# A change to a kernel

A Trainium2 kernel in Tile. Each change is traced through the code before it is run; then its result is given, and at the end why.

## The inputs

From the reference program:

~~~python
D_MODEL = 1024
BATCH = 1
SEQ = 1024
DEPTH = 2
N_MIXERS = 2
N_HGRN_LAYERS = (DEPTH + 1) // 2
N_ATTN_LAYERS = DEPTH // 2
HGRN_EXPAND = 128
HGRN_HEADS = D_MODEL // HGRN_EXPAND
HGRN_KEY_DIM = HGRN_EXPAND
HGRN_VAL_DIM = D_MODEL // HGRN_HEADS
HGRN_QK_WIDTH = HGRN_HEADS * HGRN_KEY_DIM
HGRN_V_WIDTH = HGRN_HEADS * HGRN_VAL_DIM
HGRN_IN_WIDTH = 2 * HGRN_QK_WIDTH + 2 * HGRN_V_WIDTH
HGRN_CHUNK = 64
ATTN_HEAD_DIM = 128
DILATED_GROUPS = ((128, 1), (512, 4), (2048, 16))
HEADS_PER_GROUP = 4
N_GROUPS = len(DILATED_GROUPS)
ATTN_HEADS = HEADS_PER_GROUP * N_GROUPS
ATTN_WIDTH = ATTN_HEADS * ATTN_HEAD_DIM
ROPE_THETA = 10000.0
D_FF = ((8 * D_MODEL // 3 + 255) // 256) * 256
NORM_EPS = 1e-6
kernel_name = "hgrn2_dilated_swa_interleaved_trunk"
_drawn_inputs = setup_inputs
def setup_inputs(seed: int = 0) -> dict:
    key = jax.random.key(seed)
    ks = jax.random.split(key, 13)
    f32 = jnp.float32
    def dense(k, shape, fan_in):
        return jax.random.normal(k, shape, f32) * (fan_in ** -0.5)
    def gain(k, shape):
        return 1.0 + 0.02 * jax.random.normal(k, shape, f32)
    return {
        "x": jax.random.normal(ks[0], (BATCH, SEQ, D_MODEL), f32),
        "norm_mix": gain(ks[1], (DEPTH, D_MODEL)),
        "norm_ffn": gain(ks[2], (DEPTH, D_MODEL)),
        "hgrn_w_in": dense(ks[3], (N_HGRN_LAYERS, D_MODEL, HGRN_IN_WIDTH), D_MODEL),
        "hgrn_lb_logits": 0.5 * jax.random.normal(ks[4], (DEPTH + 1, HGRN_QK_WIDTH), f32),
        "hgrn_out_norm": gain(ks[5], (N_HGRN_LAYERS, HGRN_VAL_DIM)),
        "hgrn_w_out": dense(ks[6], (N_HGRN_LAYERS, HGRN_V_WIDTH, D_MODEL), HGRN_V_WIDTH),
        "attn_w_qkv": dense(ks[7], (N_ATTN_LAYERS, D_MODEL, 3 * ATTN_WIDTH), D_MODEL),
        "attn_w_out": dense(ks[8], (N_ATTN_LAYERS, ATTN_WIDTH, D_MODEL), ATTN_WIDTH),
        "ffn_w_in": dense(ks[9], (DEPTH, D_MODEL, 2 * D_FF), D_MODEL),
        "ffn_w_down": dense(ks[10], (DEPTH, D_FF, D_MODEL), D_FF),
        "final_norm": gain(ks[11], (D_MODEL,)),
    }
def setup_inputs(seed=0):
    import zlib
    import numpy as np
    out = dict(_drawn_inputs(seed))
    spreads = {}
    factors = {'norm_mix': 3.075, 'norm_ffn': 2.955, 'hgrn_out_norm': 3.924, 'final_norm': 2.826}
    for name, (base, spread) in spreads.items():
        noise = np.random.default_rng([zlib.crc32(name.encode()), seed]).standard_normal(out[name].shape)
        drawn = base * np.exp(spread * noise) if base else spread * noise
        out[name] = __import__('jax').numpy.asarray(drawn.astype(out[name].dtype))
    for name, factor in factors.items():
        out[name] = (out[name] * factor).astype(out[name].dtype)
    return out
~~~

## The kernel

This version passes the check below.

~~~python
import math
from contextlib import ExitStack
import concourse.bass as bass
import concourse.tile as tile
from concourse import mybir
from concourse._compat import with_exitstack
F32 = mybir.dt.float32
F32R = mybir.dt.float32r
U8 = mybir.dt.uint8
AF = mybir.ActivationFunctionType
ALU = mybir.AluOpType
AX = mybir.AxisListType
P = 128
T = 1024
D = 1024
KT = D // P
H = 8
NH = 12
DFF = 2816
NF = DFF // P
FBLOCKS = (7, 8, 7)
FULL = ((0, 512), (512, 1024))
XCUTS = (FULL, ((0, 1024),))
KEEP = 2
LAST = (((0, 512),), ((512, 768),), ((768, 1024),))
STAGES = (1, 4, 16)
NMASK = 3 * len(STAGES) + 1
EPS = 1e-6
NEG = -1e38
SCALE = P ** -0.5
C_GAIN, C_FINAL, C_OUT, C_LB, C_N = 0, 32, 40, 41, 65
K_ID, K_BAND, K_DIAG, K_COS, K_SIN, K_LM = 0, 128, 384, 512, 1536, 2560
K_N = K_LM + NMASK * P
@with_exitstack
def trunk_kernel(ctx, tc, x, cols, consts, w_in, w_hout, w_qkv, w_aout, w_ffn, w_down, out):
    nc = tc.nc
    cp = ctx.enter_context(tc.tile_pool(name="cp", bufs=1))
    gp = ctx.enter_context(tc.tile_pool(name="gp", bufs=1))
    sp = ctx.enter_context(tc.tile_pool(name="sp", bufs=8))
    pmm = ctx.enter_context(tc.tile_pool(name="pmm", bufs=4, space=bass.MemoryType.PSUM))
    pax = ctx.enter_context(tc.tile_pool(name="pax", bufs=4, space=bass.MemoryType.PSUM))
    dp = ctx.enter_context(tc.tile_pool(name="dp", bufs=1, space=bass.MemoryType.DRAM))
    slots = {"wr": 2, "wx": 2, "wh": 3, "wl": 3, "ws": 4, "va": 16, "vb": 12, "vc": 8}
    def big(tag, name, dt=F32):
        return gp.tile([P, T], dt, tag=tag, name=name, bufs=slots[tag])
    def small(name, n):
        return sp.tile([P, n], F32, tag=f"s{n}", name=name, bufs=2 if n > 8 else 8)
    def mmps(name):
        return pmm.tile([P, 512], F32, tag="mm", name=name)
    def axps(name):
        return pax.tile([P, 512], F32, tag="ax", name=name)
    def hs(hh):
        return slice(hh * 512, hh * 512 + 512)
    def cs(c):
        return slice(c * P, c * P + P)
    def load_raw(src, n, name, tag="wr"):
        raw = big(tag, f"r_{name}")
        nc.sync.dma_start(raw[:, 0:n], src)
        return raw
    col = cp.tile([P, C_N], F32, name="col")
    xt = []
    early = {}
    for k in range(KT):
        t = big("vc", f"x{k}")
        if k == 0:
            nc.sync.dma_start(col[:], cols)
            early["f0"] = big("wr", "r_f0")
            nc.sync.dma_start(early["f0"][:, 0:256], w_in[H][:, 0:256])
        for a, b in XCUTS[k > 0]:
            nc.sync.dma_start(t[:, a:b], x[k][:, a:b])
        xt.append(t)
        if k == 0:
            nc.sync.dma_start(early["f0"][:, 256:D], w_in[H][:, 256:D])
        if k == 2:
            early["q0"] = load_raw(w_in[0], D, "q0")
    kon = cp.tile([P, K_COS], F32, name="kon")
    nc.sync.dma_start(kon[:], consts[:, 0:K_COS])
    ident = kon[:, K_ID:K_ID + P]
    band = kon[:, K_BAND:K_BAND + 2 * P]
    diag64 = kon[:, K_DIAG:K_DIAG + P]
    ones = cp.tile([P, P], F32, name="ones")
    nc.vector.memset(ones[:], 1.0)
    onesr = cp.tile([P, P], F32R, name="onesr")
    nc.vector.tensor_copy(onesr[:], ones[:])
    half = cp.tile([P, 8], F32, name="half")
    nc.vector.memset(half[:], -0.5)
    def split_w(src, n, name, cuts=()):
        hi = big("wh", f"h_{name}", F32R)
        lo = big("wl", f"l_{name}", F32R)
        for a, b in zip((0, *cuts), (*cuts, n)):
            nc.scalar.copy(hi[:, a:b], src[:, a:b])
            nc.vector.tensor_sub(lo[:, a:b], src[:, a:b], hi[:, a:b].bitcast(F32))
        return hi, lo
    def load_w(src, n, name, tag="wr"):
        raw = early.pop(name, None)
        if raw is None:
            raw = load_raw(src, n, name, tag)
        return split_w(raw[:, 0:n], n, name, (256,) if name == "f0" else ())
    def mm3(ps, whi, wlo, off, vs, first=True, last=True, cols=FULL):
        n = len(vs)
        for i, (vh, vl) in enumerate(vs):
            wh = whi[:, off + i * P:off + i * P + P]
            wl = wlo[:, off + i * P:off + i * P + P]
            for p, (a, b) in zip(ps, cols):
                nc.tensor.matmul(p[:, 0:b - a], wh, vh[:, a:b], start=(first and i == 0), stop=False)
                nc.tensor.matmul(p[:, 0:b - a], wh, vl[:, a:b], start=False, stop=False)
            for p, (a, b) in zip(ps, cols):
                nc.tensor.matmul(p[:, 0:b - a], wl, vh[:, a:b], start=False, stop=(last and i == n - 1))
    done_ps = {}
    def unit(src, vs, name):
        if name in done_ps:
            return done_ps.pop(name)
        whi, wlo = load_w(src, len(vs) * P, name)
        ps = [mmps(f"p_{name}_{hh}") for hh in range(2)]
        mm3(ps, whi, wlo, 0, vs)
        return ps
    def split(src, tag, name, scale=None, cuts=((0, T),)):
        hi = big(tag, f"{name}h", F32R)
        lo = big(tag, f"{name}l", F32R)
        for a, b in cuts:
            if scale is None:
                nc.scalar.copy(hi[:, a:b], src[:, a:b])
                nc.vector.tensor_sub(lo[:, a:b], src[:, a:b], hi[:, a:b].bitcast(F32))
            else:
                nc.scalar.activation(hi[:, a:b], src[:, a:b], AF.Copy, scale=scale)
                nc.vector.scalar_tensor_tensor(lo[:, a:b], src[:, a:b], scale, hi[:, a:b].bitcast(F32), ALU.mult, ALU.subtract)
        return hi, lo
    def rstd_cols(sumsq, n, width, name):
        ms = small(f"ms_{name}", 8)
        for o, s in sumsq:
            nc.vector.tensor_scalar(ms[:, o:o + s.shape[1]], s, 1.0 / width, EPS, ALU.mult, ALU.add)
        r = small(f"rs_{name}", 8)
        nc.gpsimd.tensor_tensor(r[:, 0:n], ms[:, 0:n], half[:, 0:n], op=ALU.pow)
        return r
    class Norm:
        def __init__(self, name, tag="ws"):
            self.name = name
            self.acc = big(tag, f"acc_{name}")
            self.begun = set()
        def add(self, h, k, lo=0, hi=T):
            for a in range(lo, hi, 512):
                b = min(a + 512, hi)
                first = a not in self.begun
                self.begun.add(a)
                if first:
                    nc.scalar.activation(self.acc[:, a:b], h[:, a:b], AF.Square)
                    continue
                sq = axps(f"sq_{self.name}{k}{a}")
                nc.scalar.activation(sq[:, 0:b - a], h[:, a:b], AF.Square)
                nc.vector.tensor_add(self.acc[:, a:b], self.acc[:, a:b], sq[:, 0:b - a])
        def sums(self, lo, hi):
            n = (hi - lo) // P
            ps = axps(f"nm_{self.name}{lo}")
            for c in range(n):
                nc.tensor.matmul(ps[:, cs(c)], self.acc[:, lo + c * P:lo + c * P + P], ones[:], start=True, stop=True)
            return ps[:, 0:n * P].rearrange("p (c n) -> p c n", c=n)[:, :, 0]
        def spread(self, r, o, n, key):
            ps = axps(f"rt_{self.name}{key}")
            for c in range(n):
                nc.tensor.transpose(ps[:, cs(c)], r[:, o + c:o + c + 1].to_broadcast([P, P]), ident)
            return ps
        def begin(self):
            self.r = rstd_cols([(4 * hh, self.sums(512 * hh, 512 * hh + 512)) for hh in range(2)], 8, D, self.name)
        def finish(self, tag):
            rb = big(tag, f"rb_{self.name}")
            for hh in range(2):
                nc.scalar.copy(rb[:, hs(hh)], self.spread(self.r, 4 * hh, 4, hh)[:])
            return rb
        def finish_part(self, lo, hi):
            r = rstd_cols([(0, self.sums(lo, hi))], (hi - lo) // P, D, f"{self.name}{lo}")
            return self.spread(r, 0, (hi - lo) // P, lo)
    def gain(i, k):
        return col[:, C_GAIN + i * 8 + k:C_GAIN + i * 8 + k + 1]
    v = [split(xt[k], "va", f"v0_{k}", gain(0, k), XCUTS[k > 0]) for k in range(KT)]
    for j, n in ((H, "f0"), (0, "q0")):
        done_ps[n] = unit(w_in[j], v, n)
    nm = Norm("n0")
    for k in range(KT):
        nm.add(xt[k], k)
    with tc.high_priority():
        nm.begin()
        rb = nm.finish("vb")
    lm = cp.tile([P, NMASK, 2, P], U8, name="lm")
    for i0 in range(0, NMASK, 8):
        n = min(8, NMASK - i0)
        lmf = big("ws", f"lmf{i0}")
        nc.sync.dma_start(lmf[:, 0:n * P], consts[:, K_LM + i0 * P:K_LM + (i0 + n) * P])
        for r in range(2):
            nc.vector.tensor_copy(lm[:, i0:i0 + n, r, :], lmf[:, 0:n * P].rearrange("p (i t) -> p i t", i=n))
    lg = col[:, C_LB:C_LB + 24]
    mx = small("lbm", 8)
    nc.vector.tensor_max(mx[:], lg[:, 0:8], lg[:, 8:16])
    nc.vector.tensor_max(mx[:], mx[:], lg[:, 16:24])
    ex = small("lbe", 24)
    for r in range(3):
        nc.vector.tensor_sub(ex[:, 8 * r:8 * r + 8], lg[:, 8 * r:8 * r + 8], mx[:])
    nc.scalar.activation(ex[:], ex[:], AF.Exp)
    den = small("lbd", 8)
    nc.vector.tensor_add(den[:], ex[:, 0:8], ex[:, 8:16])
    nc.vector.tensor_add(den[:], den[:], ex[:, 16:24])
    nc.vector.reciprocal(den[:], den[:])
    lb = cp.tile([P, 8], F32, name="lb")
    nc.vector.tensor_mul(lb[:], ex[:, 0:8], den[:])
    omlb = cp.tile([P, 8], F32, name="omlb")
    nc.vector.tensor_scalar(omlb[:], lb[:], -1.0, 1.0, ALU.mult, ALU.add)
    def scaled(ps, tag, name):
        t = big(tag, name)
        for hh in range(2):
            nc.vector.tensor_mul(t[:, hs(hh)], ps[hh][:], rb[:, hs(hh)])
        return t
    def gated(j, base, name):
        t = scaled(unit(w_in[base + j], v, f"{name}{j}"), "vc", f"{name}{j}")
        sg = big("wx", f"s{name}{j}")
        nc.scalar.activation(sg[:], t[:], AF.Sigmoid)
        nc.vector.tensor_mul(t[:], t[:], sg[:])
        return t
    def hgrn_fq(j):
        f = scaled(unit(w_in[H + j], v, f"f{j}"), "vc", f"f{j}")
        nc.scalar.activation(f[:], f[:], AF.Sigmoid)
        nc.vector.tensor_scalar(f[:], f[:], omlb[:, j:j + 1], lb[:, j:j + 1], ALU.mult, ALU.add)
        kk = big("vc", f"kk{j}")
        nc.vector.tensor_scalar(kk[:], f[:], -1.0, 1.0, ALU.mult, ALU.add)
        return f, kk, gated(j, 0, "q")
    def hgrn_ig(j):
        vt = scaled(unit(w_in[2 * H + j], v, f"i{j}"), "wx", f"i{j}")
        return vt, gated(j, 3 * H, "g")
    def column_sums(ps, src, hi, lo):
        nc.scalar.copy(hi, src)
        nc.vector.tensor_sub(lo, src, hi.bitcast(F32))
        nc.tensor.matmul(ps, onesr[:], hi, start=True, stop=False)
        nc.tensor.matmul(ps, onesr[:], lo, start=False, stop=True)
    def hgrn_scores(j, f, kk, q):
        at = big("ws", f"at{j}")
        qp = big("ws", f"qp{j}")
        tl = big("ws", f"tl{j}")
        for hh in range(2):
            h0 = hh * 512
            ps = axps(f"dg{j}{hh}")
            pr = big("vb", f"pr{j}{hh}", F32R)
            nc.gpsimd.tensor_mul(qp[:, hs(hh)], q[:, hs(hh)], kk[:, hs(hh)])
            column_sums(ps[:], qp[:, hs(hh)], pr[:, 0:512], pr[:, 512:T])
            nc.vector.tensor_mul(
                at[:, hs(hh)].rearrange("p (c t) -> p c t", c=4),
                ps.rearrange("p (c t) -> p c t", c=4),
                ident.unsqueeze(1).to_broadcast([P, 4, P]),
            )
            nc.vector.tensor_mul(qp[:, hs(hh)], q[:, hs(hh)], f[:, hs(hh)])
        def blocks(ap, n, m):
            return ap.rearrange("p (g b m) -> p g b m", b=n, m=m)
        space = iter([(tl, 0), (f, 0), (f, 256)])
        tot = f[:]
        for si, m in enumerate(STAGES):
            base, at0 = next(space)
            ng = T // (4 * m)
            tt_all = base[:, at0:at0 + 3 * ng].rearrange("p (g b) -> p g b", b=3)
            nxt = base[:, at0 + 3 * ng:at0 + 4 * ng]
            for hh in range(2):
                n2 = ng // 2
                gs = slice(hh * n2, hh * n2 + n2)
                mb = big("vb", f"mb{j}_{m}_{hh}")
                tv = tot.rearrange("p (g b) -> p g b", b=4)[:, gs, :]
                tt = tt_all[:, gs, :]
                qv = blocks(qp[:, hs(hh)], 4, m)
                kv = blocks(kk[:, hs(hh)], 4, m)
                mv = blocks(mb[:, 0:768], 6, m)
                nc.scalar.copy(mv[:, :, 0:3, :], qv[:, :, 1:4, :])
                nc.vector.tensor_mul(mv[:, :, 3:5, :], qv[:, :, 2:4, :], tv[:, :, 1:3].unsqueeze(3).to_broadcast([P, n2, 2, m]))
                nc.vector.tensor_mul(mv[:, :, 5, :], mv[:, :, 4, :], tv[:, :, 1:2].to_broadcast([P, n2, m]))
                pss = []
                if m == 1:
                    xp = big("vb", f"xp{j}_{hh}")
                    yh = big("vb", f"yh{j}_{hh}", F32R)
                    yl = big("vb", f"yl{j}_{hh}", F32R)
                    xv = blocks(xp[:, 0:768], 6, m)
                    for a, n in ((0, 3), (3, 2), (5, 1)):
                        nc.gpsimd.tensor_mul(xv[:, :, a:a + n, :], mv[:, :, a:a + n, :], kv[:, :, 0:n, :])
                for b in range(2):
                    ps = axps(f"lv{j}_{m}_{hh}_{b}")
                    pss.append(ps)
                    if m == 1:
                        sl = slice(b * 384, b * 384 + 384)
                        column_sums(ps[:, 0:384], xp[:, sl], yh[:, sl], yl[:, sl])
                        continue
                    for c in range(2):
                        c4 = 2 * b + c
                        nc.tensor.matmul(ps[:, c * 192:c * 192 + 192], kk[:, hh * 512 + c4 * P:hh * 512 + c4 * P + P], mb[:, c4 * 192:c4 * 192 + 192], start=True, stop=True)
                nc.vector.tensor_mul(tt[:, :, 1], tv[:, :, 2], tv[:, :, 3])
                nc.vector.tensor_mul(tt[:, :, 0], tv[:, :, 1], tt[:, :, 1])
                nc.vector.tensor_mul(nxt[:, gs], tv[:, :, 0], tt[:, :, 0])
                t0 = tv[:, :, 0:1].to_broadcast([P, n2, m])
                nc.vector.tensor_mul(qv[:, :, 1, :], qv[:, :, 1, :], t0)
                nc.vector.tensor_mul(qv[:, :, 2, :], mv[:, :, 3, :], t0)
                nc.vector.tensor_mul(qv[:, :, 3, :], mv[:, :, 5, :], t0)
                nc.vector.tensor_mul(kv[:, :, 0:2, :], kv[:, :, 0:2, :], tt[:, :, 0:2].unsqueeze(3).to_broadcast([P, n2, 2, m]))
                nc.vector.tensor_mul(kv[:, :, 2, :], kv[:, :, 2, :], tv[:, :, 3:4].to_broadcast([P, n2, m]))
                for b in range(2):
                    av = blocks(at[:, hh * 512 + b * 256:hh * 512 + b * 256 + 256], 4, m)
                    pv = blocks(pss[b][:, 0:384], 6, m)
                    for d, s0 in ((1, 0), (2, 3), (3, 5)):
                        mk = blocks(lm[:, 3 * si + d - 1].rearrange("p r t -> p (r t)"), 4, m)
                        nc.vector.copy_predicated(av[:, :, d:4, :], mk[:, :, d:4, :], pv[:, :, s0:s0 + 4 - d, :])
            tot = nxt
        tv = tot.rearrange("p (g b) -> p g b", b=2)
        nxt = f[:, 320:328]
        for hh in range(2):
            ps = axps(f"lw{j}_{hh}")
            for c in range(4):
                s = slice(hh * 512 + c * P, hh * 512 + c * P + P)
                nc.tensor.matmul(ps[:, cs(c)], kk[:, s], qp[:, s], start=True, stop=True)
            kv = blocks(kk[:, hs(hh)], 2, 64)
            qv = blocks(qp[:, hs(hh)], 2, 64)
            gs = slice(4 * hh, 4 * hh + 4)
            nc.vector.tensor_mul(kv[:, :, 0, :], kv[:, :, 0, :], tv[:, gs, 1:2].to_broadcast([P, 4, 64]))
            nc.vector.tensor_mul(qv[:, :, 1, :], qv[:, :, 1, :], tv[:, gs, 0:1].to_broadcast([P, 4, 64]))
            nc.vector.tensor_mul(nxt[:, gs], tv[:, gs, 0], tv[:, gs, 1])
            nc.vector.copy_predicated(
                at[:, hs(hh)].rearrange("p (c t) -> p c t", c=4),
                lm[:, NMASK - 1, 0].unsqueeze(1).to_broadcast([P, 4, P]),
                ps.rearrange("p (c t) -> p c t", c=4),
            )
        tot = nxt
        return kk, qp, at, tot
    def hgrn_state(j, kk, qp, at, tot, vt):
        vv = big("ws", f"vv{j}")
        for hh in range(2):
            ps = axps(f"vp{j}{hh}")
            for c in range(4):
                nc.tensor.transpose(ps[:, cs(c)], vt[:, hh * 512 + c * P:hh * 512 + c * P + P], ident)
            nc.scalar.copy(vv[:, hs(hh)], ps[:])
        kst = big("vb", f"kst{j}")
        sst = big("vb", f"sst{j}")
        for hh in range(2):
            ps = axps(f"kp{j}{hh}")
            n = 4 - hh
            for c in range(n):
                nc.tensor.transpose(ps[:, cs(c)], kk[:, hh * 512 + c * P:hh * 512 + c * P + P], ident)
            nc.scalar.copy(kst[:, hh * 512:hh * 512 + n * P], ps[:, 0:n * P])
        for hh in range(2):
            ps = axps(f"kv{j}{hh}")
            for c4 in range(4 - hh):
                c = hh * 4 + c4
                nc.tensor.matmul(ps[:, cs(c4)], kst[:, cs(c)], vv[:, cs(c)], start=True, stop=True)
                if c == 0:
                    nc.vector.tensor_copy(sst[:, cs(1)], ps[:, cs(0)])
                else:
                    nc.vector.scalar_tensor_tensor(sst[:, cs(c + 1)], sst[:, cs(c)], tot[:, c:c + 1], ps[:, cs(c4)], ALU.mult, ALU.add)
        on = big("ws", f"on{j}")
        for hh in range(2):
            ps = axps(f"op{j}{hh}")
            for c4 in range(4):
                c = hh * 4 + c4
                nc.tensor.matmul(ps[:, cs(c4)], at[:, cs(c)], vv[:, cs(c)], start=True, stop=(c == 0))
                if c:
                    nc.tensor.matmul(ps[:, cs(c4)], qp[:, cs(c)], sst[:, cs(c)], start=False, stop=True)
            oh = on[:, hs(hh)]
            nc.scalar.activation(oh, ps[:], AF.Square)
            ss = small(f"oss{j}{hh}", 4)
            nc.vector.reduce_sum(ss[:], oh.rearrange("p (c v) -> p c v", c=4), axis=AX.X)
            r = rstd_cols([(0, ss[:])], 4, P, f"o{j}{hh}")
            nc.vector.tensor_mul(
                oh.rearrange("p (c v) -> p c v", c=4),
                ps.rearrange("p (c v) -> p c v", c=4),
                r[:, 0:4].unsqueeze(2).to_broadcast([P, 4, P]),
            )
        return on
    def hgrn_tail(j, on, g):
        o = big("vb", f"o{j}")
        for hh in range(2):
            pt = axps(f"ot{j}{hh}")
            for c in range(4):
                nc.tensor.transpose(pt[:, cs(c)], on[:, hh * 512 + c * P:hh * 512 + c * P + P], ident)
            nc.vector.scalar_tensor_tensor(o[:, hs(hh)], pt[:], col[:, C_OUT:C_OUT + 1], g[:, hs(hh)], ALU.mult, ALU.mult)
        return o
    os_ = []
    pend = None
    for j in range(H):
        f, kk, q = hgrn_fq(j)
        if pend is not None:
            os_.append(hgrn_tail(*pend))
        if j == H - 1:
            vt = scaled(unit(w_in[2 * H + j], v, f"i{j}"), "wx", f"i{j}")
            sc = hgrn_scores(j, f, kk, q)
            g = gated(j, 3 * H, "g")
        else:
            vt, g = hgrn_ig(j)
            sc = hgrn_scores(j, f, kk, q)
        pend = (j, hgrn_state(j, *sc, vt), g)
    os_.append(hgrn_tail(*pend))
    ov = [split(os_[j], "va", f"ov{j}") for j in range(H)]
    hd = [dp.tile([KT, P, T], F32, name=f"hd{i}") for i in range(3)]
    OPS = ("b11", "b21", "t2", "t1", "t3", "b22", "t4")
    DORDER = [d for kk in range(4) for d in (kk, kk + 4)]
    def add_res(ps, h, k, nrm, spill, gi, name):
        for hh in range(2):
            nc.vector.tensor_add(h[:, hs(hh)], ps[hh][:], h[:, hs(hh)])
        hg = big("vc", f"{name}g{k}")
        nc.scalar.mul(hg[:], h[:], gain(gi, k))
        nrm.add(h, k)
        nc.sync.dma_start(spill[k], h[:])
        return hg
    def ffn_operands(kk, top, bot, tags, name):
        o = {n: big(tags[i], f"{name}{n}_{kk}", F32R) for i, n in enumerate(OPS)}
        def put(n, src):
            hi, lo = o[n][:, 0:512], o[n][:, 512:T]
            nc.scalar.copy(hi, src)
            nc.vector.tensor_sub(lo, src, hi.bitcast(F32))
        a = big("vc", f"{name}ta{kk}")
        b = big("vc", f"{name}tb{kk}")
        t1, t2, t3, t4 = a[:, 0:512], a[:, 512:T], b[:, 0:512], b[:, 512:T]
        put("b11", top[:, hs(0)])
        put("b21", bot[:, hs(0)])
        nc.vector.tensor_sub(t1, top[:, hs(1)], top[:, hs(0)])
        nc.vector.tensor_sub(t2, bot[:, hs(1)], t1)
        put("t2", t2)
        put("t1", t1)
        nc.gpsimd.tensor_sub(t3, bot[:, hs(1)], top[:, hs(1)])
        put("t3", t3)
        put("b22", bot[:, hs(1)])
        nc.gpsimd.tensor_sub(t4, bot[:, hs(0)], t2)
        put("t4", t4)
        return o
    def product(pool, w, off, ops, n, name):
        ps = pool(f"p{n}_{name}")
        whi, wlo = w
        for kk in range(4):
            wh = whi[:, off + kk * P:off + kk * P + P]
            wl = wlo[:, off + kk * P:off + kk * P + P]
            bh, bl = ops[kk][n][:, 0:512], ops[kk][n][:, 512:T]
            nc.tensor.matmul(ps[:], wh, bh, start=(kk == 0), stop=False)
            nc.tensor.matmul(ps[:], wh, bl, start=False, stop=False)
            nc.tensor.matmul(ps[:], wl, bh, start=False, stop=(kk == 3))
        return ps[:]
    w_head = {}
    def ffn_w_head(l, f):
        nm = f"{l}_{f}"
        ga = load_raw(w_ffn[l, f], D, f"fg{nm}")
        up = load_raw(w_ffn[l, NF + f], D, f"fu{nm}", "wx")
        wa = split_w(ga[:], T, f"fa{nm}")
        s12 = big("vb", f"s12{nm}")
        nc.vector.tensor_add(s12[:, 512:T], up[:, 0:512], up[:, 512:T])
        nc.vector.tensor_sub(s12[:, 0:512], s12[:, 512:T], ga[:, 0:512])
        w12 = split_w(s12[:], T, f"fb{nm}")
        return ga, up, s12, wa, w12
    def ffn_in(l, ops, nrm, act):
        for f in range(NF):
            nm = f"{l}_{f}"
            ga, up, s12, wa, w12 = w_head.pop(l) if f == 0 else ffn_w_head(l, f)
            s34 = big(("va", "vb")[l], f"s34{nm}")
            nc.vector.tensor_sub(s34[:, 0:512], ga[:, 0:512], up[:, 0:512])
            nc.vector.tensor_sub(s34[:, 512:T], ga[:, 512:T], s12[:, 0:512])
            w34 = split_w(s34[:], T, f"fc{nm}")
            w22 = split_w(up[:, 512:T], 512, f"fd{nm}")
            t = big("vc", f"t{nm}")
            z = big("vc", f"z{nm}")
            g = big("vc", f"g{nm}")
            u = big("vc", f"u{nm}")
            s1, u2, s5, u3 = t[:, 0:512], t[:, 512:T], z[:, 0:512], z[:, 512:T]
            nc.scalar.copy(s1, product(mmps, wa, 0, ops, "b11", nm))
            nc.vector.tensor_add(g[:, hs(0)], product(axps, wa, 512, ops, "b21", nm), s1)
            if f == 0:
                nrm.begin()
            nc.vector.tensor_add(u2, product(mmps, w12, 0, ops, "t2", nm), s1)
            nc.scalar.copy(s5, product(axps, w12, 512, ops, "t1", nm))
            nc.vector.tensor_add(s1, u2, s5)
            nc.vector.tensor_add(u3, product(mmps, w34, 0, ops, "t3", nm), u2)
            nc.vector.tensor_add(u[:, hs(1)], u3, s5)
            nc.vector.tensor_add(g[:, hs(1)], product(axps, w34, 512, ops, "b22", nm), s1)
            nc.vector.tensor_add(u[:, hs(0)], product(mmps, w22, 0, ops, "t4", nm), u3)
            if f == 0:
                rb = nrm.finish("vc")
            nc.vector.tensor_mul(g[:], g[:], rb[:])
            nc.scalar.activation(g[:], g[:], AF.Silu)
            nc.vector.tensor_mul(u[:], u[:], rb[:])
            nc.vector.tensor_mul(g[:], g[:], u[:])
            nc.sync.dma_start(act[f], g[:])
    def ffn_down(l, act, spill, done):
        h = []
        for d in range(KT):
            t = big("vc", f"h{l}_{d}")
            nc.sync.dma_start(t[:], spill[d])
            h.append(t)
        f0 = 0
        for bi, nf in enumerate(FBLOCKS):
            n = nf * P
            acts = []
            for i in range(nf):
                tags = ("va", "va") if bi == 1 else (("vb", "vb") if i < 6 else ("ws", "ws"))
                st = big("wx", f"st{l}_{f0 + i}")
                nc.sync.dma_start(st[:], act[f0 + i])
                acts.append(split(st, tags[0], f"ac{l}_{f0 + i}"))
            last = bi == len(FBLOCKS) - 1
            kept = {}
            for pi, part in enumerate(LAST if last and l == 1 else (FULL,)):
                seq = range(KT) if pi % 2 == 0 else range(KT - 1, -1, -1)
                for d in seq:
                    o = f0 * D + d * n
                    nm = f"fw{l}_{bi}_{d}_{part[0][0]}"
                    if d in kept:
                        whi, wlo = kept.pop(d)
                    else:
                        whi, wlo = load_w(w_down[l][:, o:o + n], n, nm, "wx" if last and d % 2 else "wr")
                    if d in seq[-KEEP:]:
                        kept[d] = whi, wlo
                    ps = [mmps(f"p{nm}_{i}") for i in range(len(part))]
                    mm3(ps, whi, wlo, 0, acts, cols=part)
                    for i, (a, b) in enumerate(part):
                        nc.vector.tensor_add(h[d][:, a:b], ps[i][:, 0:b - a], h[d][:, a:b])
                    if last:
                        done(h, d, part[0][0], part[-1][1], seq.index(d))
            f0 += nf
        return h
    op_tags = (
        ["vb"] * 10 + ["ws"] * 3 + ["va"] * 15,
        ["vb"] * 2 + ["ws"] * 3 + ["va"] * 16 + ["vb"] * 7,
    )
    def mixer_out(l, spill, load, vs, parts, name):
        nrm = Norm(name)
        h, ops = {}, {}
        def weights(d):
            n = len(vs) // parts * P
            return [load_w((w_hout, w_aout)[l][d][:, i * n:i * n + n], n, f"{name}w{d}_{i}") for i in range(parts)]
        for d in DORDER:
            t = big("vc", f"{name}h{d}")
            nc.sync.dma_start(t[:], load[d])
            ws = weights(d)
            if d == KT - 1:
                w_head[l] = ffn_w_head(l, 0)
            ps = [mmps(f"p_{name}{d}_{hh}") for hh in range(2)]
            m = len(vs) // parts
            for i, (whi, wlo) in enumerate(ws):
                mm3(ps, whi, wlo, 0, vs[i * m:i * m + m], first=(i == 0), last=(i == parts - 1))
            h[d] = add_res(ps, t, d, nrm, spill, 2 * l + 1, name)
            if d >= 4:
                ops[d - 4] = ffn_operands(d - 4, h[d - 4], h[d], op_tags[l][7 * (d - 4):7 * (d - 3)], name)
        return ops, nrm
    ops, nm = mixer_out(0, hd[0], x, ov, 1, "n1")
    act0 = dp.tile([NF, P, T], F32, name="act0")
    ffn_in(0, ops, nm, act0)
    nm = Norm("n2")
    v = [None] * KT
    def done0(h, d, lo, hi, i):
        nm.add(h[d], d)
        nc.sync.dma_start(hd[1][d], h[d][:])
        v[d] = split(h[d], "va", f"v2_{d}", gain(2, d))
    ffn_down(0, act0, hd[0], done0)
    nm.begin()
    done_ps["aq0"] = unit(w_qkv[0], v, "aq0")
    rb = nm.finish("vc")
    cb = big("vc", "cb")
    sb = big("vc", "sb")
    nc.sync.dma_start(cb[:], consts[:, K_COS:K_COS + T])
    nc.sync.dma_start(sb[:], consts[:, K_SIN:K_SIN + T])
    nc.vector.tensor_mul(cb[:], cb[:], rb[:])
    nc.vector.tensor_mul(sb[:], sb[:], rb[:])
    def tok(t, dil, hh):
        if dil == 1:
            return t[:, hs(hh)]
        n = 512 // dil
        return t.rearrange("p (r i) -> p i r", r=dil)[:, hh * n:hh * n + n, :]
    def nat(t, dil):
        return t if dil == 1 else t.rearrange("p (i r) -> p i r", r=dil)
    def rope(ps, dil, name):
        t = big("vc", name)
        bb = big("wx", f"{name}b")
        for hh in range(2):
            nc.vector.tensor_mul(bb[0:64, hs(hh)], ps[hh][64:128, :], sb[64:128, hs(hh)])
            nc.vector.tensor_mul(bb[64:128, hs(hh)], ps[hh][0:64, :], sb[0:64, hs(hh)])
            tv = tok(t, dil, hh)
            nc.vector.tensor_mul(tv, nat(ps[hh][:], dil), nat(cb[:, hs(hh)], dil))
            nc.vector.tensor_add(tv, tv, nat(bb[:, hs(hh)], dil))
        return t
    def attn_scores(j, gi, st):
        dil = (1, 4, 16)[gi]
        n = gi * 4 + j
        q = rope(unit(w_qkv[n], v, f"aq{n}"), dil, f"aq{n}")
        k = rope(unit(w_qkv[NH + n], v, f"ak{n}"), dil, f"ak{n}")
        blocks = []
        for b in range(8):
            if gi == 2 or (gi == 1 and b % 2 == 0) or b == 0:
                blocks.append((b, [b], diag64 if gi == 2 else band[:, P:2 * P]))
            else:
                blocks.append((b, [b - 1, b], band))
        order = sorted(blocks, key=lambda z: -len(z[1]))
        place = {}
        ptiles = []
        room = 0
        for b, ks, mask in order:
            if room < len(ks) * P:
                ptiles.append(big("ws", f"ap{n}_{len(ptiles)}"))
                room = T
            place[b] = ptiles[-1][:, T - room:T - room + len(ks) * P]
            room -= len(ks) * P
        ng = small(f"ng{n}", 8)
        cur = None
        for b, ks, mask in order:
            w = len(ks) * P
            if cur is None or cur[1] + w > 512:
                cur = [axps(f"as{n}_{b}"), 0]
            ps = cur[0][:, cur[1]:cur[1] + w]
            cur[1] += w
            nc.tensor.matmul(ps, q[:, cs(b)], k[:, ks[0] * P:ks[0] * P + w], start=True, stop=True)
            nc.vector.tensor_tensor_reduce(
                out=place[b], in0=ps, in1=mask, scale=1.0, scalar=-3e38, op0=ALU.add, op1=ALU.max,
                accum_out=st[:, gi, b, 0:1],
            )
        nc.vector.tensor_scalar_mul(ng[:], st[:, gi, :, 0], -SCALE)
        for b, ks, mask in order:
            nc.scalar.activation(place[b], place[b], AF.Exp, bias=ng[:, b:b + 1], scale=SCALE, accum_out=st[:, gi, b, 1:2])
        return blocks, place
    def attn_value(j, gi):
        dil = (1, 4, 16)[gi]
        n = gi * 4 + j
        pv = unit(w_qkv[2 * NH + n], v, f"av{n}")
        vt = big("wx", f"avt{n}")
        for hh in range(2):
            nc.vector.tensor_mul(tok(vt, dil, hh), nat(pv[hh][:], dil), nat(rb[:, hs(hh)], dil))
        vv = big("vc", f"avv{n}")
        for hh in range(2):
            ps = axps(f"avp{n}{hh}")
            for c in range(4):
                nc.tensor.transpose(ps[:, cs(c)], vt[:, hh * 512 + c * P:hh * 512 + c * P + P], ident)
            nc.scalar.copy(vv[:, hs(hh)], ps[:])
        return vv
    def attn_out(j, gi, vv, blocks, place):
        dil = (1, 4, 16)[gi]
        n = gi * 4 + j
        o = big("vb", f"ao{n}")
        pts = {}
        for hh in range(2):
            pairs = [(b, i, kc) for b in range(4 * hh, 4 * hh + 4) for i, kc in enumerate(blocks[b][1])]
            t = big("wx", f"apt{n}_{hh}")
            for g1 in range(0, len(pairs), 4):
                grp = pairs[g1:g1 + 4]
                ps = axps(f"apx{n}_{hh}_{g1}")
                for c, (b, i, kc) in enumerate(grp):
                    nc.tensor.transpose(ps[:, cs(c)], place[b][:, cs(i)], ident)
                    pts[(b, kc)] = t[:, cs(g1 + c)]
                nc.scalar.copy(t[:, g1 * P:(g1 + len(grp)) * P], ps[:, 0:len(grp) * P])
        for hh in range(2):
            ps = axps(f"apo{n}{hh}")
            for b in range(4 * hh, 4 * hh + 4):
                ks = blocks[b][1]
                for i, kc in enumerate(ks):
                    nc.tensor.matmul(ps[:, cs(b % 4)], vv[:, cs(kc)], pts[(b, kc)], start=(i == 0), stop=(i == len(ks) - 1))
            if dil == 1:
                nc.scalar.copy(o[:, hs(hh)], ps[:])
            else:
                r = dil // 2
                sl = slice(hh * r, hh * r + r)
                nc.scalar.copy(o.rearrange("p (i r) -> p r i", r=dil)[:, sl, :], ps.rearrange("p (r i) -> p r i", r=r))
        return o
    def attn_weights(j, st):
        dn = dp.tile([T, 3, 2], F32, name=f"dn{j}")
        nc.sync.dma_start(dn[:, 0, :].rearrange("(b p) s -> p b s", p=P), st[:, 0])
        for c in range(2):
            nc.sync.dma_start(
                dn[c * 512:c * 512 + 512, 1, :].rearrange("(p r) s -> p r s", r=4),
                st[:, 1].rearrange("p (r c) s -> p r c s", c=2)[:, :, c, :],
            )
        for r1 in range(2):
            nc.sync.dma_start(
                dn[:, 2, :].rearrange("(i c r) s -> i c r s", c=8, r=2)[:, :, r1, :],
                st[r1 * 64:r1 * 64 + 64, 2],
            )
        cm = small(f"cm{j}", 48)
        nc.sync.dma_start(cm[:], dn.rearrange("(p k) g s -> p (k g s)", k=8))
        cv = cm.rearrange("p (k g s) -> p g s k", g=3, s=2)
        mx = small(f"amx{j}", 8)
        nc.vector.tensor_max(mx[:], cv[:, 0, 0, :], cv[:, 1, 0, :])
        nc.vector.tensor_max(mx[:], mx[:], cv[:, 2, 0, :])
        e = small(f"ae{j}", 24)
        ev = e.rearrange("p (g k) -> p g k", g=3)
        nc.vector.tensor_sub(ev, cv[:, :, 0, :], mx.unsqueeze(1).to_broadcast([P, 3, 8]))
        nc.scalar.activation(e[:], e[:], AF.Exp, scale=SCALE)
        le = small(f"ale{j}", 24)
        lv = le.rearrange("p (g k) -> p g k", g=3)
        nc.vector.tensor_mul(lv, ev, cv[:, :, 1, :])
        den = small(f"ad{j}", 8)
        nc.vector.tensor_add(den[:], lv[:, 0, :], lv[:, 1, :])
        nc.vector.tensor_add(den[:], den[:], lv[:, 2, :])
        nc.vector.reciprocal(den[:], den[:])
        nc.vector.tensor_mul(ev, ev, den.unsqueeze(1).to_broadcast([P, 3, 8]))
        dw = dp.tile([3, T], F32, name=f"dw{j}")
        nc.sync.dma_start(dw.rearrange("g (p k) -> p g k", k=8), ev)
        return dw
    def attn_merge(j, dw, os3):
        for gi in range(3):
            wb = big("ws", f"wb{j}_{gi}")
            nc.sync.dma_start(wb[:], dw[gi].partition_broadcast(P))
            nc.vector.tensor_mul(os3[gi][:], os3[gi][:], wb[:])
    worder = []
    for j in range(4):
        st = sp.tile([P, 3, 8, 2], F32, tag="st", name=f"st{j}", bufs=2)
        os3 = []
        for gi in range(3):
            blocks, place = attn_scores(j, gi, st)
            if gi == 2:
                dw = attn_weights(j, st)
            vv = attn_value(j, gi)
            os3.append(attn_out(j, gi, vv, blocks, place))
        attn_merge(j, dw, os3)
        worder += os3
    ov = [split(o, "va" if i < 8 else "vb", f"aov{i}") for i, o in enumerate(worder)]
    ops, nm = mixer_out(1, hd[2], hd[1], ov, 2, "n3")
    act1 = dp.tile([NF, P, T], F32, name="act1")
    ffn_in(1, ops, nm, act1)
    nf_ = Norm("n4")
    ends, todo = [], []
    def emit(h, ps, k, lo, hi):
        y = big("va", f"y{k}_{lo}")
        for i in range(2):
            nc.vector.scalar_tensor_tensor(
                y[:, i * (hi - lo):(i + 1) * (hi - lo)], h[k + i][:, lo:hi],
                col[:, C_FINAL + k + i:C_FINAL + k + i + 1], ps[:, 0:hi - lo], ALU.mult, ALU.mult,
            )
        nc.sync.dma_start(
            out[k:k + 2, :, lo:hi].rearrange("k p t -> p k t"),
            y[:, 0:2 * (hi - lo)].rearrange("p (k t) -> p k t", k=2),
        )
    def done1(h, d, lo, hi, i):
        nf_.add(h[d], d, lo, hi)
        end = i == KT - 1
        if todo and i > 3:
            emit(*todo.pop(0))
        if end:
            ends.append((lo, hi))
        if ends and (hi == T if end else i == 3):
            a, b = ends.pop()
            ps = nf_.finish_part(a, b)
            todo.extend((h, ps, k, a, b) for k in range(0, KT, 2))
        while todo and end and hi == T:
            emit(*todo.pop(0))
    ffn_down(1, act1, hd[2], done1)
def _layout(inputs):
    import numpy as np
    f32 = np.float32
    a = {k: np.asarray(w) for k, w in inputs.items()}
    def units(w):
        kk, n = w.shape
        return w.reshape(kk // P, P, n // P, P).transpose(2, 1, 0, 3).reshape(n // P, P, kk)
    cols = np.zeros((P, C_N), f32)
    gains = [a["norm_mix"][0], a["norm_ffn"][0], a["norm_mix"][1], a["norm_ffn"][1], a["final_norm"]]
    for i, g in enumerate(gains):
        cols[:, i * 8:i * 8 + 8] = g.reshape(8, P).T
    cols[:, C_OUT] = a["hgrn_out_norm"][0]
    cols[:, C_LB:C_LB + 24] = a["hgrn_lb_logits"].reshape(3, 8, P).transpose(2, 0, 1).reshape(P, 24)
    i = np.arange(P)
    consts = np.zeros((P, K_N), f32)
    consts[:, K_ID:K_ID + P] = np.eye(P, dtype=f32)
    kr = np.arange(2 * P)[None, :]
    consts[:, K_BAND:K_BAND + 2 * P] = np.where((kr <= i[:, None] + P) & (kr >= i[:, None]), 0.0, NEG)
    consts[:, K_DIAG:K_DIAG + P] = np.where((i[:, None] // 64 == i[None, :] // 64) & (i[None, :] <= i[:, None]), 0.0, NEG)
    theta = (10000.0 ** (np.arange(0, P, 2) / P)).astype(f32)
    inv = f32(1.0) / theta
    ang = (np.arange(T, dtype=f32)[None, :] * inv[:, None]).astype(f32)
    cos, sin = np.cos(ang), np.sin(ang)
    consts[:, K_COS:K_COS + T] = np.concatenate([cos, cos])
    consts[:, K_SIN:K_SIN + T] = np.concatenate([sin, -sin])
    masks = []
    for m in STAGES:
        sb, tb = i[:, None] // m, i[None, :] // m
        masks += [(sb // 4 == tb // 4) & (sb == tb - d) for d in (1, 2, 3)]
    masks.append((i[:, None] < 64) & (i[None, :] >= 64))
    consts[:, K_LM:K_N] = np.concatenate(masks, axis=1)
    down = []
    for l in range(2):
        w = a["ffn_w_down"][l].reshape(NF, P, KT, P)
        parts, f0 = [], 0
        for nf in FBLOCKS:
            parts.append(w[f0:f0 + nf].transpose(1, 2, 0, 3).reshape(P, nf * D))
            f0 += nf
        down.append(np.concatenate(parts, axis=1))
    aout = a["attn_w_out"][0].reshape(3, 4, P, D).transpose(1, 0, 2, 3).reshape(NH * P, D)
    arrays = {
        "x": a["x"][0].T.reshape(KT, P, T),
        "cols": cols,
        "consts": consts,
        "w_in": units(a["hgrn_w_in"][0]),
        "w_hout": units(a["hgrn_w_out"][0]),
        "w_qkv": units(a["attn_w_qkv"][0]),
        "w_aout": units(aout),
        "w_ffn": np.stack([units(a["ffn_w_in"][l]) for l in range(2)]),
        "w_down": np.stack(down),
    }
    return {k: np.ascontiguousarray(w) for k, w in arrays.items()}
def kernel(**inputs):
    import numpy as _np
    import concourse.bacc as _bacc
    import concourse.tile as _tile
    from concourse import mybir as _mybir
    from concourse.bass_utils import run_bass_kernel_spmd as _run
    nc = _bacc.Bacc("TRN2", target_bir_lowering=False, num_devices=1)
    arrays, args = {}, []
    for name, a in _layout(inputs).items():
        arrays[f"in_{name}_dram"] = a
        args.append(nc.dram_tensor(f"in_{name}_dram", a.shape, _mybir.dt.from_np(a.dtype), kind="ExternalInput").ap())
    args.append(nc.dram_tensor("out_0_dram", (KT, P, T), _mybir.dt.float32, kind="ExternalOutput").ap())
    with _tile.TileContext(nc) as tc:
        trunk_kernel(tc, *args)
    r = _run(nc, [arrays], core_ids=[0])
    got = r.results[0]["out_0_dram"]
    return _np.ascontiguousarray(got.reshape(D, T).T).reshape(1, T, D)
~~~

## The check

Each version is built for the chip and then run in the instruction-level simulator with its race detector on. The run must end, and the outputs must be finite and agree with the reference within bounds. A version can fail by a data race, a semaphore race, a deadlock, NaN or inf, wrong values, a read of memory that it has not written, or a refusal by the build. The simulator fills memory that was never written with NaN and refuses most reads of bytes that still belong to an earlier tile. Tile gives a tile its slot at its first write; tiles of one tag take their slots in the order in which the code first writes them, while other ready work may be reordered; a deadlock over slots is found when the kernel is built. The race detector takes semaphore waits and drains, with what follows from them, as order. Queue order serves between TensorE's matmuls and transposes, except in the row-tile case below; on another engine it does not order a compute instruction's write after an earlier compute instruction's read, whatever the distance. It also counts as data races, when nothing orders them, two engines on one PSUM bank and 32-partition quadrant, reads included; two matmuls from different row tiles of one tiling mode into one bank and quadrant; and two Pool instructions in which different Q7 cores both read or both write the same 16 partitions, the cores being counted from each operand's start partition. A wait on an engine's compute instruction covers its earlier compute instructions. Most reads of SBUF or PSUM bytes last written under another tensor's name are refused, padding included.

## Change 1, to the kernel above

~~~diff
--- before.py
+++ after.py
@@ -40,7 +40,7 @@
     pmm = ctx.enter_context(tc.tile_pool(name="pmm", bufs=4, space=bass.MemoryType.PSUM))
     pax = ctx.enter_context(tc.tile_pool(name="pax", bufs=4, space=bass.MemoryType.PSUM))
     dp = ctx.enter_context(tc.tile_pool(name="dp", bufs=1, space=bass.MemoryType.DRAM))
-    slots = {"wr": 2, "wx": 2, "wh": 3, "wl": 3, "ws": 4, "va": 16, "vb": 12, "vc": 8}
+    slots = {"wr": 2, "wx": 2, "wh": 3, "wl": 3, "ws": 4, "va": 16, "vb": 12, "vc": 7}
     def big(tag, name, dt=F32):
         return gp.tile([P, T], dt, tag=tag, name=name, bufs=slots[tag])
     def small(name, n):
@@ -419,17 +419,33 @@
         nc.gpsimd.tensor_sub(t4, bot[:, hs(0)], t2)
         put("t4", t4)
         return o
-    def product(pool, w, off, ops, n, name):
-        ps = pool(f"p{n}_{name}")
+    def product(ps, w, off, ops, n, seeded=False):
         whi, wlo = w
         for kk in range(4):
             wh = whi[:, off + kk * P:off + kk * P + P]
             wl = wlo[:, off + kk * P:off + kk * P + P]
             bh, bl = ops[kk][n][:, 0:512], ops[kk][n][:, 512:T]
-            nc.tensor.matmul(ps[:], wh, bh, start=(kk == 0), stop=False)
+            nc.tensor.matmul(ps[:], wh, bh, start=(kk == 0 and not seeded), stop=False)
             nc.tensor.matmul(ps[:], wh, bl, start=False, stop=False)
             nc.tensor.matmul(ps[:], wl, bh, start=False, stop=(kk == 3))
-        return ps[:]
+    def quarters(wa, w12, w34, w22, ops, s5, hook, name):
+        p1, p5 = axps(f"p1_{name}"), axps(f"p5_{name}")
+        p2, p3 = mmps(f"p2_{name}"), mmps(f"p3_{name}")
+        product(p1, wa, 0, ops, "b11")
+        nc.scalar.copy(p2[:], p1[:])
+        product(p5, w12, 512, ops, "t1")
+        nc.scalar.copy(s5[:], p5[:])
+        hook()
+        product(p2, w12, 0, ops, "t2", True)
+        nc.scalar.copy(p3[:], p2[:])
+        product(p1, wa, 512, ops, "b21", True)
+        yield p1
+        product(p3, w34, 0, ops, "t3", True)
+        yield p3
+        product(p2, w34, 512, ops, "b22", True)
+        yield p2
+        product(p3, w22, 0, ops, "t4", True)
+        yield p3
     w_head = {}
     def ffn_w_head(l, f):
         nm = f"{l}_{f}"
@@ -450,27 +466,23 @@
             nc.vector.tensor_sub(s34[:, 512:T], ga[:, 512:T], s12[:, 0:512])
             w34 = split_w(s34[:], T, f"fc{nm}")
             w22 = split_w(up[:, 512:T], 512, f"fd{nm}")
-            t = big("vc", f"t{nm}")
-            z = big("vc", f"z{nm}")
+            s5 = gp.tile([P, 512], F32, tag="hf", name=f"s5{nm}", bufs=2)
             g = big("vc", f"g{nm}")
             u = big("vc", f"u{nm}")
-            s1, u2, s5, u3 = t[:, 0:512], t[:, 512:T], z[:, 0:512], z[:, 512:T]
-            nc.scalar.copy(s1, product(mmps, wa, 0, ops, "b11", nm))
-            nc.vector.tensor_add(g[:, hs(0)], product(axps, wa, 512, ops, "b21", nm), s1)
-            if f == 0:
-                nrm.begin()
-            nc.vector.tensor_add(u2, product(mmps, w12, 0, ops, "t2", nm), s1)
-            nc.scalar.copy(s5, product(axps, w12, 512, ops, "t1", nm))
-            nc.vector.tensor_add(s1, u2, s5)
-            nc.vector.tensor_add(u3, product(mmps, w34, 0, ops, "t3", nm), u2)
-            nc.vector.tensor_add(u[:, hs(1)], u3, s5)
-            nc.vector.tensor_add(g[:, hs(1)], product(axps, w34, 512, ops, "b22", nm), s1)
-            nc.vector.tensor_add(u[:, hs(0)], product(mmps, w22, 0, ops, "t4", nm), u3)
+            q = quarters(wa, w12, w34, w22, ops, s5, nrm.begin if f == 0 else lambda: None, nm)
+            c11 = next(q)
+            u3 = next(q)
+            nc.vector.tensor_add(u[:, hs(1)], u3[:], s5[:])
+            u4 = next(q)
+            nc.vector.tensor_add(g[:, hs(1)], u4[:], s5[:])
+            c21 = next(q)
             if f == 0:
                 rb = nrm.finish("vc")
-            nc.vector.tensor_mul(g[:], g[:], rb[:])
+            nc.vector.tensor_mul(g[:, hs(0)], c11[:], rb[:, hs(0)])
+            nc.vector.tensor_mul(g[:, hs(1)], g[:, hs(1)], rb[:, hs(1)])
             nc.scalar.activation(g[:], g[:], AF.Silu)
-            nc.vector.tensor_mul(u[:], u[:], rb[:])
+            nc.vector.tensor_mul(u[:, hs(0)], c21[:], rb[:, hs(0)])
+            nc.vector.tensor_mul(u[:, hs(1)], u[:, hs(1)], rb[:, hs(1)])
             nc.vector.tensor_mul(g[:], g[:], u[:])
             nc.sync.dma_start(act[f], g[:])
     def ffn_down(l, act, spill, done):
~~~

### Trace

**Step 1. The hunks.**
- `slots`: tag `vc` drops from 8 to 7 buffers of [128, 1024] fp32, 4 KiB per partition each. Every `big("vc", …)` shares these.
- `product` now takes a PSUM tile and a `seeded` flag that removes `start` from the first matmul.
- New generator `quarters`: two `ax` banks (p1, p5), two `mm` banks (p2, p3), with ScalarE copies PSUM to PSUM and PSUM to s5.
- `ffn_in`: t and z (`vc`) disappear. A new tag `hf` [128, 512], 2 buffers, holds s5. g and u are written from PSUM, s5 and rb.

**Step 2. Space.** `vc` gives back 4096 bytes per partition. `hf` takes 2 × 2048 = 4096. The sum is unchanged, so the SBUF total is that of the passing version.

**Step 3. The arithmetic of `quarters`.** Old: s1 = P1, c11 = P1 + P(b21), u2 = P(t2) + P1, s5 = P(t1), s1' = u2 + s5, u3 = P(t3) + u2, u.hi = u3 + s5, g.hi = P(b22) + u2 + s5, u.lo = P(t4) + u3.
New: p1 = P1, p2 seeded with P1, then + t2 gives u2. p3 is seeded with u2. p1 += b21 gives c11. p3 += t3 gives u3, and u.hi = u3 + s5. p2 += b22, and g.hi = p2 + s5. p3 += t4 gives u.lo. Weight offsets: wa 0 and 512, w12 0 for t2 and 512 for t1, w34 0 and 512, w22 0. All match the old calls.

The generator resumes after each `yield`. The u.hi add reads p3 in code before `product(p3, …, "t4", True)` is issued, so the tracked read-before-write dependency holds the t4 matmuls. The g rows are multiplied by rb half by half, and both halves are written before `Silu`. The values agree.

**Step 4. Are the seeds added to?** The Trainium skill's PSUM page says that ScalarE writes leave the written bits alone, and that a matmul without the first-matmul flag adds where the bit is set and overwrites where it is clear. So p2 and p3 depend on the bits of their banks. Both are `mm` tiles.

Before `ffn_in(0)`, `mm` tiles are written only by `unit` and `mixer_out`, through `mm3` with `cols=FULL`: 512 columns, 128 output partitions, beginning with `start=True`. That sets every bit of the bank, and the four `mm` slots have all been used by then. Inside `ffn_in` no matmul with `start` touches a p2 or p3 bank, so the bits stay set. Before `ffn_in(1)` all users are again full width; the 256-column parts of `LAST` come only in `ffn_down(1)`, afterwards. For p1, `product(p1, wa, 0, ops, "b11")` starts the bank itself and b21 continues it. The seeds are added to.

**Step 5. Operand rules.** `nc.scalar.copy(p2[:], p1[:])` writes fp32 to PSUM, which ScalarE may do. `tensor_add(u…, u3[:], s5[:])` and `tensor_mul(…, c11[:], rb…)` have one PSUM input each. No Pool instruction touches PSUM. p1, p5, p2 and p3 are distinct live tiles, so distinct banks. The `nrm.begin` hook takes up to two `ax` tiles beside p1 and p5, and `nrm.finish` two more in code while c11 is still unread; each of those is read by its own evacuation. p5 is done after the s5 copy, so `ax` keeps turning over.

**Step 6. `vc` with 7 slots: the opening.** x7 needs the slot of one of x0 to x6, for example that of x0, whose last accessor is `nm.add(xt[0], 0)`. That is a ScalarE square into `acc_n0` (tag `ws`, free) and depends on x0 alone. It stands in code after `split` of x7 and after the units, but no tile order ties it to x7: it is ready work and can be issued while the x7 load waits. Hence no necessary cycle, provided the scheduler moves it ahead.

**Step 7. `vc` in the middle phases.** HGRN holds the pending g plus f, kk and q, then another g: 5. In `mixer_out`, a pair holds h and g for two d's, then ta and tb, and h is released after `add_res`; 7 suffices in code order. `ffn_in` now holds g, u and rb. Attention holds rb, cb and sb, plus q, k and vv: 6. None needs eight at once.

**Step 8. `vc` in `ffn_down(0)`.** The lines:
`for d in range(KT): t = big("vc", f"h{l}_{d}"); nc.sync.dma_start(t[:], spill[d])`.
h0 to h6 take the seven slots. When may h0 be released? Its accessors are the `tensor_add` into `h[0]` in blocks 0, 1 and 2, and then `done0`: `nm.add`, the store to `hd[1]`, and `split`. `done` runs only under `if last:`, at bi = 2. The same is true of h1 to h6. So h7's load waits until block 2 is finished for some d, the earliest in code being d = 0.

Can block 2 get that far without h7? For l = 0 the part is `FULL` and seq is 0..7.
- Block 0, d = 0..6: the `mm` pairs fill, are added to h[d], and are freed.
- Block 0, d = 7: two `mm` banks are filled. `nc.vector.tensor_add(h[d][:, a:b], ps[i]…, h[d]…)` reads h7, which is not loaded. Both banks stay held.
- Block 1, d = 0..6: acts in `va`, 8 × 2 = 16 slots. The remaining two `mm` banks serve each d in turn.
- Block 1, d = 7: the last two banks are filled, and its add also needs h7. All four `mm` banks are now held.
- Block 2, d = 0: `mmps` needs a bank and none is free.

Could block 2's d = 0 overtake block 1's d = 7? Tiles of one tag are first written in code order, so no. Could any h be released otherwise? Each of h0 to h6 has an add in block 2 that needs an `mm` bank.

**Step 9. The cycle.** h7's load → release of one of h0..h6 → block 2 add → block 2 matmul → `mm` bank → release of the d = 7 banks → add into h7 → h7's load. Reordering ready work cannot open it, because every edge is a slot or a data dependency. `ffn_down(1)` has the same structure.

**Step 10. Weighing.** The seeded accumulation, the operands and the space all close. The `vc` reduction matches the removal of t and z in `ffn_in`, but not the eight residual tiles of `ffn_down`. That cycle is certain on every schedule and would be met while the kernel is scheduled, before any simulation. The forecast is a deadlock over slots found by the build.

Verdict before the run: it deadlocks (chance of passing: 3 in 100).

### Result

The version deadlocked.

~~~text
DeadlockException: Deadlock detected!
Tile h0_7_8112 (needed by I-8113, InstDMACopy from kernel.py::492) is waiting for a slot of tag 'vc' of pool 'gp' (bufs=7); all of that tag's slots are held by h0_0_8098, h0_1_8100, h0_2_8102, h0_3_8104, h0_4_8106, h0_5_8108, h0_6_8110.
Tile r_fw0_2_7_0_9563 (needed by I-9564, InstDMACopy from kernel.py::58) is waiting for a slot of tag 'wx' of pool 'gp' (bufs=2); all of that tag's slots are held by r_fw0_2_3_0_9311, r_fw0_2_5_0_9437.
Tile pfw0_2_0_0_0_9132 (needed by I-9134, InstMatmult from kernel.py::105) is waiting for a slot of tag 'mm' of pool 'pmm' (bufs=4); all of that tag's slots are held by pfw0_0_7_0_0_8526, pfw0_0_7_0_1_8527, pfw0_1_7_0_0_9032, pfw0_1_7_0_1_9033.
Tile h_fw0_2_3_0_9313 (needed by I-9315, InstTensorCopy from kernel.py::91) is waiting for a slot of tag 'wh' of pool 'gp' (bufs=3); all of that tag's slots are held by h_fw0_2_0_0_9128, h_fw0_2_1_0_9187, h_fw0_2_2_0_9250.
Tile r_aq0_9641 (needed by I-9642, InstDMACopy from kernel.py::58) is waiting for a slot of tag 'wr' of pool 'gp' (bufs=2); all of that tag's slots are held by r_fw0_2_4_0_9374, r_fw0_2_6_0_9500.
If the tiles on a line above must be live at the same time, raise bufs= for their tag or give some of them another tag.
  line 810, in kernel: with _tile.TileContext(nc) as tc:
~~~

## Trying a fix

Steps 8 and 9 found it: h0_7_8112 waits while h0_0_8098 to h0_6_8110 hold bufs=7 of `vc`, and pfw0_2_0_0_0_9132 waits for the four `mm` banks of the two d = 7 pairs. `vc` needs eight slots again, paid for by moving s5 from `hf` to `vc`.

~~~diff
--- before.py
+++ after.py
@@ -41,5 +41,5 @@
     pax = ctx.enter_context(tc.tile_pool(name="pax", bufs=4, space=bass.MemoryType.PSUM))
     dp = ctx.enter_context(tc.tile_pool(name="dp", bufs=1, space=bass.MemoryType.DRAM))
-    slots = {"wr": 2, "wx": 2, "wh": 3, "wl": 3, "ws": 4, "va": 16, "vb": 12, "vc": 7}
+    slots = {"wr": 2, "wx": 2, "wh": 3, "wl": 3, "ws": 4, "va": 16, "vb": 12, "vc": 8}
     def big(tag, name, dt=F32):
         return gp.tile([P, T], dt, tag=tag, name=name, bufs=slots[tag])
@@ -435,5 +435,5 @@
         nc.scalar.copy(p2[:], p1[:])
         product(p5, w12, 512, ops, "t1")
-        nc.scalar.copy(s5[:], p5[:])
+        nc.scalar.copy(s5[:, 0:512], p5[:])
         hook()
         product(p2, w12, 0, ops, "t2", True)
@@ -467,5 +467,5 @@
             w34 = split_w(s34[:], T, f"fc{nm}")
             w22 = split_w(up[:, 512:T], 512, f"fd{nm}")
-            s5 = gp.tile([P, 512], F32, tag="hf", name=f"s5{nm}", bufs=2)
+            s5 = big("vc", f"s5{nm}")
             g = big("vc", f"g{nm}")
             u = big("vc", f"u{nm}")
@@ -473,7 +473,7 @@
             c11 = next(q)
             u3 = next(q)
-            nc.vector.tensor_add(u[:, hs(1)], u3[:], s5[:])
+            nc.vector.tensor_add(u[:, hs(1)], u3[:], s5[:, 0:512])
             u4 = next(q)
-            nc.vector.tensor_add(g[:, hs(1)], u4[:], s5[:])
+            nc.vector.tensor_add(g[:, hs(1)], u4[:], s5[:, 0:512])
             c21 = next(q)
             if f == 0:
~~~

Eight `vc` slots hold h0 to h7 in both `ffn_down` calls, and x0 to x7 at the opening. The space total equals the passing version's, since `hf` is gone. In `ffn_in`, s5, g and u beside rb need fewer slots than the old t, z, g, u and rb. The remaining risk is the seeding, not yet simulated: every `mm` bank must have its written-bits set, as the full-width `mm3` groups should leave them. Chance of passing: 88 in 100.

The patched version stopped with an error in the simulator.

~~~text
RuntimeError: I-5305: start=False matmul into p2_0_0_5262 outside an open accumulation group in that PSUM bank (none started, already stopped, or the data belongs to another group): missing start=True?
~~~

### A second try, on top of the first

The deadlock over `vc` is gone; a fault that it hid now shows. The message names I-5305, a matmul into p2_0_0_5262, the p2 tile of `quarters` for layer 0, f = 0. That bank was filled by `nc.scalar.copy(p2[:], p1[:])`; then `product(p2, w12, 0, ops, "t2", True)` begins with `start=False`, so no group is open for this data. Step 4 looked only at the bits. The change's `kk == 0 and not seeded` set it off. The same slip stands at p3 with t3, and at p1 with b21, p2 with b22 and p3 with t4, whose groups were stopped at `kk == 3`. Every seeded group must open in this patch with a TensorE write of the seed: an identity matmul with `start=True` from an SBUF copy. Leaving groups open instead would read them before their stop.

~~~diff
--- before.py
+++ after.py
@@ -420,11 +420,13 @@
         put("t4", t4)
         return o
-    def product(ps, w, off, ops, n, seeded=False):
+    def product(ps, w, off, ops, n, seed=None):
         whi, wlo = w
+        if seed is not None:
+            nc.tensor.matmul(ps[:], ident, seed, start=True, stop=False)
         for kk in range(4):
             wh = whi[:, off + kk * P:off + kk * P + P]
             wl = wlo[:, off + kk * P:off + kk * P + P]
             bh, bl = ops[kk][n][:, 0:512], ops[kk][n][:, 512:T]
-            nc.tensor.matmul(ps[:], wh, bh, start=(kk == 0 and not seeded), stop=False)
+            nc.tensor.matmul(ps[:], wh, bh, start=(kk == 0 and seed is None), stop=False)
             nc.tensor.matmul(ps[:], wh, bl, start=False, stop=False)
             nc.tensor.matmul(ps[:], wl, bh, start=False, stop=(kk == 3))
@@ -432,18 +434,21 @@
         p1, p5 = axps(f"p1_{name}"), axps(f"p5_{name}")
         p2, p3 = mmps(f"p2_{name}"), mmps(f"p3_{name}")
+        t = big("vc", f"t{name}")
+        s1, u2, u3 = t[:, 0:512], t[:, 512:T], s5[:, 512:T]
         product(p1, wa, 0, ops, "b11")
-        nc.scalar.copy(p2[:], p1[:])
+        nc.scalar.copy(s1, p1[:])
         product(p5, w12, 512, ops, "t1")
         nc.scalar.copy(s5[:, 0:512], p5[:])
         hook()
-        product(p2, w12, 0, ops, "t2", True)
-        nc.scalar.copy(p3[:], p2[:])
-        product(p1, wa, 512, ops, "b21", True)
+        product(p2, w12, 0, ops, "t2", s1)
+        nc.scalar.copy(u2, p2[:])
+        product(p1, wa, 512, ops, "b21", s1)
         yield p1
-        product(p3, w34, 0, ops, "t3", True)
+        product(p3, w34, 0, ops, "t3", u2)
+        nc.scalar.copy(u3, p3[:])
         yield p3
-        product(p2, w34, 512, ops, "b22", True)
+        product(p2, w34, 512, ops, "b22", u2)
         yield p2
-        product(p3, w22, 0, ops, "t4", True)
+        product(p3, w22, 0, ops, "t4", u3)
         yield p3
     w_head = {}
~~~

All six groups now open with `start=True` and stop before any read, so the bank's earlier state no longer matters. The space total stays, and `ffn_in` holds t, s5, g, u and rb, five of eight `vc` slots, as the passing version did. New are fp32 identity matmuls of 512 columns in groups with fp32r ones. They carry each seed with fp32 accuracy, and the sums keep their old terms; a rule against mixing the dtypes is the main doubt. Chance of passing: 85 in 100.

The patched version passed the check.

The run confirms both cures for the check; on a chip the patched version was not run. It gives up the ScalarE seeds, the smaller `vc` and `hf`, and half-tiles return for s1, u2 and u3. "All six groups" is wrong: `quarters` has seven, five of them seeded. "Every seeded group must open" is too wide: with the bits set, as step 4 finds, hardware adds. The five seeds were not tested singly.

## Why change 1 failed

The first rule comes from the deadlock message: a tile waits while all slots of its tag are held. The kernel before the change had the same `ffn_down` lines, protected by eight `vc` slots.

The second rule comes from the simulator's message: a matmul with `start=False`, as `product` issues it here, needs an open accumulation group in its bank, and one that holds this data. A ScalarE copy opens none, and a stopped group is no longer open. Set written-bits do not satisfy that rule. Before the change every product opened its own group with `start=(kk == 0)`, and s1 and u2 were added from SBUF by VectorE.

The Trainium skill's PSUM page advises putting a seed other than zero through TensorE, by an identity matmul that carries the first-matmul flag. The last patch does that, so its sums no longer depend on what earlier matmuls left in the bits.

On a chip. The build stops while the instructions are being ordered, so no program exists and nothing reaches a chip.

The trace in hindsight. Step 8 decided the first fault, and its slot count and bank count hold.

Step 6 rested on the scheduler moving the square of x0 forward. The report lists no x tile as waiting, so that doubt is closed. Step 9's remark on `ffn_down(1)` was not run with seven slots, though its first two blocks follow the same lines.

The seeded sums of steps 3 to 5 were not reached in the failing version, because the build stopped first. The first try reached them and was refused. Step 4 asks whether the bits are set, which settles what hardware does, but not whether a group is open, which the simulator also asks. Step 10's "the seeded accumulation, the operands and the space all close" is therefore too strong for this check.

The patched version keeps the arithmetic of step 3 but seeds through TensorE. Its pass says nothing of whether the ScalarE seeds would give the right values.

To carry over. When a change lowers the slot count of a shared tag because one function needs fewer tiles, count the tiles live at once in every other function that uses the tag, and follow which PSUM banks are held while the missing one waits. Where a matmul drops `start`, look for the open group that it continues, and not for the written-bits alone.
